# A change to a kernel

A Trainium2 kernel in Tile. Each change is traced through the code before it is run; then its result is given, and at the end why.

## The inputs

From the reference program:

~~~python
D_MODEL = 1024
BATCH = 1
SEQ = 128
DEPTH = 2
DEC_BATCH = 1
DEC_SEQ = 256
PAST_LEN = 128
GRID_W = 64
N_HEADS = 8
QK_NOPE = 64
QK_ROPE = 32
V_HEAD = 64
KV_LORA = 256
Q_LORA = 384
MLA_W = N_HEADS * V_HEAD
LRU_W = 512
LRU_BLOCKS = 8
LRU_BD = LRU_W // LRU_BLOCKS
LRU_C = 8.0
CONV_W = 4
CONV_LEFT = 2
D_FF = 2816
IN_W = Q_LORA + KV_LORA + QK_ROPE + 2 * LRU_W
IN_SPLITS = (Q_LORA, Q_LORA + KV_LORA, Q_LORA + KV_LORA + QK_ROPE, Q_LORA + KV_LORA + QK_ROPE + LRU_W)
MIX_W = MLA_W + LRU_W
N_MOD = 9
ALPHA = (2.0 * DEPTH) ** 0.25
BETA = (8.0 * DEPTH) ** -0.25
ROPE_BASE = 10000.0
ATTN_SCALE = 1.0 / math.sqrt(QK_NOPE + QK_ROPE)
Q_BLOCK = 128
LN_EPS = 1e-5
RMS_EPS = 1e-6
kernel_name = "hybrid_mla_rglru_diffusion_step"
_drawn_inputs = setup_inputs
def setup_inputs(seed: int = 0) -> dict:
    key = jax.random.key(seed)
    ks = iter(jax.random.split(key, 32))
    f32 = jnp.float32
    def nrm(shape, s):
        return jax.random.normal(next(ks), shape, f32) * s
    lam_u = jax.random.uniform(next(ks), (DEPTH, 2, LRU_W), f32, 0.9, 0.999)
    return {
        "x_prompt": nrm((BATCH, SEQ, D_MODEL), 1.0),
        "x_sample": nrm((DEC_BATCH, DEC_SEQ, D_MODEL), 1.0),
        "cache_ckv": nrm((DEC_BATCH, DEPTH, PAST_LEN, KV_LORA), 1.0),
        "cache_krope": nrm((DEC_BATCH, DEPTH, PAST_LEN, QK_ROPE), 1.0),
        "state_lru": nrm((DEC_BATCH, DEPTH, 2, LRU_W), 0.5),
        "c": nrm((DEC_BATCH, D_MODEL), 1.0),
        "c_ctx": nrm((D_MODEL,), 1.0),
        "w_mod": nrm((DEPTH, D_MODEL, N_MOD * D_MODEL), 0.5 * D_MODEL ** -0.5),
        "b_mod": nrm((DEPTH, N_MOD * D_MODEL), 0.02),
        "ln_g": 1.0 + nrm((DEPTH, 3, D_MODEL), 0.02),
        "ln_b": nrm((DEPTH, 3, D_MODEL), 0.02),
        "w_ffn_up": nrm((DEPTH, 2, D_MODEL, 2 * D_FF), D_MODEL ** -0.5),
        "w_ffn_down": nrm((DEPTH, 2, D_FF, D_MODEL), BETA * D_FF ** -0.5),
        "w_in": nrm((DEPTH, D_MODEL, IN_W), D_MODEL ** -0.5),
        "q_norm_g": 1.0 + nrm((DEPTH, Q_LORA), 0.02),
        "kv_norm_g": 1.0 + nrm((DEPTH, KV_LORA), 0.02),
        "w_uq": nrm((DEPTH, Q_LORA, N_HEADS * (QK_NOPE + QK_ROPE)), Q_LORA ** -0.5),
        "w_ukv": nrm((DEPTH, KV_LORA, N_HEADS * (QK_NOPE + V_HEAD)), KV_LORA ** -0.5),
        "conv_w": nrm((DEPTH, CONV_W, LRU_W), CONV_W ** -0.5),
        "conv_b": nrm((DEPTH, LRU_W), 0.02),
        "lru_w_a": nrm((DEPTH, 2, LRU_BLOCKS, LRU_BD, LRU_BD), LRU_BD ** -0.5),
        "lru_b_a": nrm((DEPTH, 2, LRU_W), 0.1),
        "lru_w_x": nrm((DEPTH, 2, LRU_BLOCKS, LRU_BD, LRU_BD), LRU_BD ** -0.5),
        "lru_b_x": nrm((DEPTH, 2, LRU_W), 0.1),
        "lru_lambda": jnp.log(lam_u) - jnp.log1p(-lam_u),
        "w_o": nrm((DEPTH, MIX_W, D_MODEL), BETA * MIX_W ** -0.5),
    }
def setup_inputs(seed=0):
    import zlib
    import numpy as np
    out = dict(_drawn_inputs(seed))
    spreads = {}
    factors = {'cache_ckv': 8.0,
     'cache_krope': 8.0,
     'state_lru': 6.961,
     'q_norm_g': 8.0,
     'kv_norm_g': 2.802,
     'w_uq': 4.656,
     'lru_b_a': 2.804}
    for name, (base, spread) in spreads.items():
        noise = np.random.default_rng([zlib.crc32(name.encode()), seed]).standard_normal(out[name].shape)
        drawn = base * np.exp(spread * noise) if base else spread * noise
        out[name] = __import__('jax').numpy.asarray(drawn.astype(out[name].dtype))
    for name, factor in factors.items():
        out[name] = (out[name] * factor).astype(out[name].dtype)
    return out
~~~

## The kernel

This version passes the check below. Parts that the changes do not touch are left out, as marked.

~~~python
import math
from contextlib import ExitStack
import concourse.bass as bass
import concourse.tile as tile
from concourse import mybir
from concourse.masks import make_identity
from concourse._compat import with_exitstack
F32 = mybir.dt.float32
F32R = mybir.dt.float32r
AF = mybir.ActivationFunctionType
ALU = mybir.AluOpType
AX = mybir.AxisListType
PSUM = bass.MemoryType.PSUM
P = 128
D = 1024
KD = D // P
NC_TOK = 128
NL_TOK = 256
T = NC_TOK + NL_TOK
PAST = 128
DEPTH = 2
GRID_W = 64
H = 8
DN = 64
DR = 32
DV = 64
KV = 256
QL = 384
LW = 512
NLC = LW // P
LBD = 64
LRU_C = 8.0
CONV_W = 4
DFF = 2816
NF = DFF // P
O_CQ, O_KV, O_KR, O_UX, O_UG = 0, 384, 640, 672, 1184
N_MOD = 9
WM_AHEAD = 3
PIECE_AHEAD = 150
CHAIN_AHEAD = 200
ALPHA = (2.0 * DEPTH) ** 0.25
ATTN_SCALE = 1.0 / math.sqrt(DN + DR)
LN_EPS = 1e-5
RMS_EPS = 1e-6
ROPE_BASE = 10000.0
GELU_C = math.sqrt(2.0 / math.pi)
COND = ((0, NC_TOK), (NC_TOK, T))
@with_exitstack
def hybrid_step_kernel(ctx: ExitStack, tc: tile.TileContext, A):
    nc = tc.nc
    const = ctx.enter_context(tc.tile_pool(name="const", bufs=1))
    act = ctx.enter_context(tc.tile_pool(name="act", bufs=1))
    stage = ctx.enter_context(tc.tile_pool(name="stage", bufs=3))
    split_pool = ctx.enter_context(tc.tile_pool(name="split", bufs=3))
    wmp = ctx.enter_context(tc.tile_pool(name="wmp", bufs=3))
    tmp = ctx.enter_context(tc.tile_pool(name="tmp", bufs=2))
    ps_a = ctx.enter_context(tc.tile_pool(name="ps_a", bufs=4, space=PSUM))
    ps_g = ctx.enter_context(tc.tile_pool(name="ps_g", bufs=1, space=PSUM))
    ps_m = ctx.enter_context(tc.tile_pool(name="ps_m", bufs=3, space=PSUM))
    n_ps = [0]
    def acc_tile():
        n_ps[0] += 1
        return ps_a.tile([P, 512], F32, tag="acc", name=f"acc{n_ps[0]}")
    def misc_tile():
        n_ps[0] += 1
        return ps_m.tile([P, 512], F32, tag="ms", name=f"ms{n_ps[0]}")
    ident = const.tile([P, P], F32, name="ident")
    make_identity(nc, ident)
    ones32 = const.tile([P, 32], F32, name="ones32")
    nc.vector.memset(ones32, 1.0)
    mean_w = const.tile([P, P], F32, name="mean_w")
    nc.vector.memset(mean_w, 1.0 / D)
    mhalf = const.tile([P, 4], F32, name="mhalf")
    nc.vector.memset(mhalf, -0.5)
    def selector(name, entries, n):
        t = const.tile([P, n], F32, name=name)
        nc.vector.memset(t, 0.0)
        for row, col, v in entries:
            nc.vector.memset(t[row : row + 1, col : col + 1], v)
        return t
    sel_kv = selector("sel_kv", [(0, 0, 1 / KV), (32, 0, 1 / KV)], 1)
    sel_q = selector("sel_q", [(0, 0, 1 / QL), (32, 0, 1 / QL), (64, 0, 1 / QL)], 1)
    groups = [
        [("c", A["c"].rearrange("b (r p) -> (b r) p", p=P)),
         ("c_ctx", A["c_ctx"].rearrange("(r p) -> r p", p=P)),
         ("b_mod0", A["b_mod"][0].rearrange("(r p) -> r p", p=P)),
         ("conv_w", A["conv_w"].rearrange("l k (r p) -> (l k r) p", p=P))],
        [("b_mod1", A["b_mod"][1].rearrange("(r p) -> r p", p=P)),
# ... lines 89 to 98 left out
    vec = {}
    def load_small(gi):
        rows = sum(ap.shape[0] for _, ap in groups[gi])
        nat = tmp.tile([P, P], F32, tag="nat", name=f"nat{gi}")
        r = 0
        for _, ap in groups[gi]:
            nc.sync.dma_start(nat[r : r + ap.shape[0], :], ap)
            r += ap.shape[0]
        ps = misc_tile()
        nc.tensor.transpose(ps[:, :rows], nat[:rows, :], ident[:rows, :rows])
        t = const.tile([P, rows], F32, name=f"small{gi}")
# ... lines 110 to 115 left out
    sil = const.tile([P, KD, 32], F32, name="sil")
    nc.vector.memset(sil, 0.0)
    nc.scalar.activation(sil[:, :, 0:1], vec["c_ctx"].unsqueeze(2), AF.Silu)
    nc.scalar.activation(sil[:, :, 1:2], vec["c"].unsqueeze(2), AF.Silu)
    modv = [const.tile([P, N_MOD, KD, 2], F32, name=f"modv{l}") for l in range(DEPTH)]
    class Pump:
        def __init__(self, groups):
            self.steps = []
            for gi, (mods, c0, c1) in enumerate(groups):
                nk = 2 if len(mods) * (c1 - c0) <= KD else 1
                self.steps += [(gi, mods, c0, c1, k, nk) for k in range(0, KD, nk)]
            self.tiles, self.loaded, self.done = {}, 0, 0
        def load(self, ahead):
            while self.loaded < min(len(self.steps), self.done + ahead):
                gi, mods, c0, c1, k, nk = self.steps[self.loaded]
                wm = wmp.tile([P, 2 * D], F32, tag="wm", name=f"wm{gi}_{k}")
                w = (c1 - c0) * P
                joined = len(mods) > 1 and w == D and all(x == (mods[0][0], mods[0][1] + i) for i, x in enumerate(mods))
                parts = [(mods[0], len(mods) * w)] if joined else [(x, w) for x in mods]
                o = 0
                for (l, m), n in parts:
                    src = A["w_mod"][l, k * P : (k + nk) * P, m * D + c0 * P : m * D + c0 * P + n]
                    nc.sync.dma_start(wm[:, o : o + nk * n].rearrange("p (k c) -> p k c", k=nk),
                                      src.rearrange("(k p) c -> p k c", p=P))
                    o += nk * n
                self.tiles[self.loaded] = wm
                self.loaded += 1
        def step(self, n=1):
            for _ in range(n):
                self.load(1)
                gi, mods, c0, c1, k0, nk = self.steps[self.done]
                wm = self.tiles.pop(self.done)
                nm, ncc = len(mods), c1 - c0
                n = nm * ncc * 32
                if k0 == 0:
                    self.ps = ps_g.tile([P, 512], F32, tag="gm", name=f"gm{gi}")
                wv = wm[:, : nm * nk * ncc * P].rearrange("p (m k x g i) -> p k g m x i", m=nm, k=nk, x=ncc, g=4)
                for kk in range(nk):
                    k = k0 + kk
                    for g in range(4):
                        nc.tensor.matmul(self.ps[32 * g : 32 * g + 32, :n], sil[:, k, :], wv[:, kk, g],
                                         start=(k == 0), stop=(k == KD - 1))
                self.done += 1
                if k0 + nk == KD:
                    tt = tmp.tile([P, 16, 32], F32, tag="gmt", name=f"gmt{gi}", bufs=1)
                    nc.vector.transpose(tt.rearrange("p a b -> p (a b)")[:, :n], self.ps[:, :n])
                    for i, (l, m) in enumerate(mods):
                        nc.vector.tensor_tensor(
                            modv[l][:, m, c0:c1], tt[:, i * ncc : (i + 1) * ncc, 0:2],
                            vec[f"b_mod{l}"][:, m * KD + c0 : m * KD + c1].unsqueeze(2).to_broadcast([P, ncc, 2]), op=ALU.add)
    half = KD // 2
    pump = Pump([([(0, 0), (0, 1)], 0, half), ([(0, 0), (0, 1)], half, KD)]
                + [(g, 0, KD) for g in ([(0, 2), (0, 3)], [(0, 4), (0, 5)], [(0, 6), (0, 7)], [(0, 8), (1, 0)],
                                        [(1, 1), (1, 2)], [(1, 3), (1, 4)], [(1, 5), (1, 6)], [(1, 7)], [(1, 8)])])
    X = act.tile([P, KD, T], F32, name="X")
    def h_tiles(name):
        hh = act.tile([P, KD, T], F32R, tag="hh", name=f"hh_{name}")
        hl = act.tile([P, KD, T], F32R, tag="hl", name=f"hl_{name}")
        return hh, hl
    def load_x(pool):
        xn = []
        for i in range(T // P):
            xn.append(pool.tile([P, D], F32, name=f"xn{i}"))
            nc.sync.dma_start(xn[i], A["x_prompt"][0] if i == 0 else A["x_sample"][0, (i - 1) * P : i * P])
        for c in range(KD):
            ps = acc_tile()
            for i in range(T // P):
                nc.tensor.transpose(ps[:, i * P : (i + 1) * P], xn[i][:, c * P : (c + 1) * P], ident)
            nc.scalar.mul(X[:, c, :], ps[:, :T], ALPHA)
    def split_affine(hh, hl, c, G, B):
        h32 = tmp.tile([P, T], F32, tag="t1", bufs=3, name=f"h32_{n_ps[0]}_{c}")
        for r, (t0, t1) in enumerate(COND):
            nc.scalar.activation(hh[:, c, t0:t1], X[:, c, t0:t1], AF.Identity,
                                 bias=B[:, c, r : r + 1], scale=G[:, c, r : r + 1])
            if c % 2:
                nc.scalar.activation(h32[:, t0:t1], X[:, c, t0:t1], AF.Identity,
                                     bias=B[:, c, r : r + 1], scale=G[:, c, r : r + 1])
            else:
                nc.vector.tensor_scalar(h32[:, t0:t1], X[:, c, t0:t1], G[:, c, r : r + 1], B[:, c, r : r + 1],
                                        op0=ALU.mult, op1=ALU.add)
        nc.vector.tensor_tensor(hl[:, c, :], h32, hh[:, c, :].bitcast(F32), op=ALU.subtract)
    n_w = [0]
    def load_w(parts, turn=None):
        n_w[0] += 1
        ws = stage.tile([P, 2048], F32, tag="ws", name=f"ws{n_w[0]}")
        for view, src in parts:
            nc.sync.dma_start(view(ws), src)
        if turn is not None:
            turn(ws)
        return ws
    def load_rows(w, r0, nk, c0, ncol):
        def view(t):
            return t[:, : nk * ncol].rearrange("p (k c) -> p k c", c=ncol)
        return view(load_w([(view, w[r0 : r0 + nk * P, c0 : c0 + ncol].rearrange("(k p) c -> p k c", p=P))]))
    def piece(src):
        n_w[0] += 1
        _, a, b = src.shape
        parts = []
        for tag in ("wh", "wl"):
            t = split_pool.tile([P, 1024], F32R, tag=tag, name=f"{tag}{n_w[0]}")
            parts.append(t[:, : a * b].rearrange("p (a b) -> p a b", b=b))
        with tc.high_priority(offset=PIECE_AHEAD):
            nc.scalar.copy(parts[0], src)
            nc.vector.tensor_tensor(parts[1], src, parts[0].bitcast(F32), op=ALU.subtract)
        return parts
    def mm3(ps, wh, wl, xh, xl, start, stop):
        nc.tensor.matmul(ps, wh, xh, start=start, stop=False)
        nc.tensor.matmul(ps, wh, xl, start=False, stop=False)
        nc.tensor.matmul(ps, wl, xh, start=False, stop=stop)
    def product(ps, w, col, hh, hl, nk=KD):
        wh, wl = piece(w[:, :, col : col + P])
        for k in range(nk):
            mm3(ps, wh[:, k], wl[:, k], hh[:, k, :], hl[:, k, :], k == 0, k == nk - 1)
    def rstd_columns(ps, n, eps, name):
        v = tmp.tile([P, 4], F32, tag="v4", name=f"v_{name}")
        nc.vector.tensor_scalar(v[:, :n], ps, 1.0, eps, op0=ALU.mult, op1=ALU.add)
        r = tmp.tile([P, 4], F32, tag="r4", name=f"r_{name}")
        nc.gpsimd.tensor_tensor(r[:, :n], v[:, :n], mhalf[:, :n], op=ALU.pow)
        return r
    class Residual:
        def __init__(self, name, gate):
            self.name, self.gate = name, gate
            self.sums = [tmp.tile([P, T], F32, tag=f"sum{i}", name=f"sum{i}_{name}", bufs=1) for i in range(2)]
        def add(self, c, ps):
            last = c == KD - 1
            with tc.high_priority(offset=CHAIN_AHEAD) if last else ExitStack():
# ... lines 242 to 245 left out
                if c > 0:
                    sq = tmp.tile([P, T], F32, tag="sq", name=f"sq_{self.name}_{c}", bufs=3)
# ... lines 248 to 250 left out
            if not last:
                nc.gpsimd.tensor_tensor(self.sums[0], X[:, 0, :] if c == 1 else self.sums[0], X[:, c, :], op=ALU.add)
                nc.gpsimd.tensor_tensor(self.sums[1], self.sums[1], sq, op=ALU.add)
                if c == KD - 2:
                    pa = misc_tile()
                    for j in range(2):
                        self.columns(pa, j, self.sums[j])
                    self.part = tmp.tile([P, 3, 2], F32, tag="pa", name=f"pa_{self.name}", bufs=1)
                    nc.vector.tensor_copy(self.part, pa[:, :6].rearrange("p (a b) -> p a b", b=2))
            else:
                self.tail = (X[:, c, :], sq)
        def columns(self, pt, j, src):
            for i in range(T // P):
                nc.tensor.matmul(pt[:, 2 * i + j : 2 * i + j + 1], src[:, i * P : (i + 1) * P], mean_w[:, 0:1],
                                 start=True, stop=True)
        def moments(self, broadcast):
            name = self.name
            with tc.high_priority(offset=CHAIN_AHEAD):
                pt, pm = misc_tile(), None
                self.columns(pt, 0, self.tail[0])
                if broadcast:
                    pm = misc_tile()
                    nc.tensor.matmul(pm[:, :T], mean_w, self.sums[0], start=True, stop=False)
                    nc.tensor.matmul(pm[:, :T], mean_w, self.tail[0], start=False, stop=True)
                self.columns(pt, 1, self.tail[1])
                mv = tmp.tile([P, 3, 2], F32, tag="mv", name=f"mv_{name}")
                nc.vector.tensor_tensor(mv, pt[:, :6].rearrange("p (a b) -> p a b", b=2), self.part, op=ALU.add)
                m2 = tmp.tile([P, 4], F32, tag="m2", name=f"m2_{name}")
                nc.vector.tensor_tensor(m2[:, :3], mv[:, :, 0], mv[:, :, 0], op=ALU.mult)
                nc.vector.scalar_tensor_tensor(m2[:, :3], mv[:, :, 1], LN_EPS, m2[:, :3], op0=ALU.add, op1=ALU.subtract)
                rs = tmp.tile([P, 4], F32, tag="r4", name=f"r_{name}")
                nc.gpsimd.tensor_tensor(rs[:, :3], m2[:, :3], mhalf[:, :3], op=ALU.pow)
            return pm, mv, rs
        def normalise(self):
            pm, _, rs = self.moments(True)
            pr = misc_tile()
            for i in range(3):
                nc.tensor.matmul(pr[:, i * P : (i + 1) * P], rs[:, i : i + 1].to_broadcast([P, P]), ident, start=True, stop=True)
            for c in range(KD):
                nc.vector.tensor_tensor(X[:, c, :], X[:, c, :], pm[:, :T], op=ALU.subtract)
                nc.vector.tensor_tensor(X[:, c, :], X[:, c, :], pr[:, :T], op=ALU.mult)
                yield c
    class LastResidual(Residual):
        def __init__(self, name, gate):
            super().__init__(name, gate)
            t = [wmp.tile([P, 2 * D], F32, tag="wm", name=f"last{i}") for i in range(3)]
            self.rows = [t[0][:, :D], t[0][:, D:], t[1][:, :D]]
            self.g, self.b = t[2][:, :D], t[2][:, D:]
            l = DEPTH - 1
            nc.sync.dma_start(self.g, A["ln_g"][l, 2].partition_broadcast(P))
            nc.sync.dma_start(self.b, A["ln_b"][l, 2].partition_broadcast(P))
        def add(self, c, ps):
            super().add(c, ps)
            pt = misc_tile()
            for i in range(3):
                nc.tensor.transpose(pt[:, i * P : (i + 1) * P], X[:, c, i * P : (i + 1) * P], ident)
            for i in range(3):
                (nc.vector.tensor_copy if i == 2 else nc.scalar.copy)(self.rows[i][:, c * P : (c + 1) * P], pt[:, i * P : (i + 1) * P])
        def finish(self, dsts):
            _, mv, rs = self.moments(False)
            for i, dst in enumerate(dsts):
                r = self.rows[i]
                for h in range(2):
                    s = slice(h * D // 2, (h + 1) * D // 2)
                    nc.vector.scalar_tensor_tensor(r[:, s], r[:, s], mv[:, i, 0:1], self.g[:, s], op0=ALU.subtract, op1=ALU.mult)
                    nc.vector.scalar_tensor_tensor(r[:, s], r[:, s], rs[:, i : i + 1], self.b[:, s], op0=ALU.mult, op1=ALU.add)
                    nc.sync.dma_start(dst[:, s], r[:, s])
    def boundary_vectors(l, s, nl, nm):
        g = vec["ln_g"][:, (3 * l + s) * KD : (3 * l + s + 1) * KD]
        b = vec["ln_b"][:, (3 * l + s) * KD : (3 * l + s + 1) * KD]
        gb, bb = (x.unsqueeze(2).to_broadcast([P, KD, 2]) for x in (g, b))
        G = tmp.tile([P, KD, 2], F32, tag="G", name=f"G{l}{s}")
        B = tmp.tile([P, KD, 2], F32, tag="B", name=f"B{l}{s}")
        ag = tmp.tile([P, 2, KD], F32, tag="ag", name=f"ag{l}{s}")
        nc.vector.scalar_tensor_tensor(G, modv[nl][:, nm + 1], 1.0, gb, op0=ALU.add, op1=ALU.mult)
        nc.vector.scalar_tensor_tensor(B, modv[nl][:, nm + 1], 1.0, bb, op0=ALU.add, op1=ALU.mult)
        nc.vector.tensor_tensor(B, B, modv[nl][:, nm], op=ALU.add)
        nc.vector.tensor_scalar_mul(ag[:, 0], g, ALPHA)
        nc.vector.tensor_scalar_mul(ag[:, 1], b, ALPHA)
        return G, B, ag
    def next_input(res, l, s, nl, nm, steps):
        G, B, ag = boundary_vectors(l, s, nl, nm)
        hh, hl = h_tiles(f"{nl}{nm}")
        pump.step(steps)
        for c in res.normalise():
            split_affine(hh, hl, c, G, B)
        for c in range(KD):
            nc.gpsimd.tensor_scalar(X[:, c, :], X[:, c, :], ag[:, 0, c : c + 1], ag[:, 1, c : c + 1],
                                    op0=ALU.mult, op1=ALU.add)
        return hh, hl
    def ffn(l, s, hh, hl, up_steps, down_steps, first=None, residual=Residual):
        wu, wd = A["w_ffn_up"][l, s], A["w_ffn_down"][l, s]
        with tc.tile_pool(name=f"ffn{l}{s}", bufs=1) as fp:
            gh = fp.tile([P, NF, T], F32R, name=f"gh{l}{s}")
            gl = fp.tile([P, NF, T], F32R, name=f"gl{l}{s}")
            for j in range(NF // 2):
                if j == 0 and first is not None:
                    wg, wx = first
                else:
                    wg, wx = (load_rows(wu, 0, KD, o + 2 * P * j, 2 * P) for o in (0, DFF))
                for i in range(2):
                    f = 2 * j + i
                    pg, px = acc_tile(), acc_tile()
                    product(pg[:, :T], wg, i * P, hh, hl)
                    product(px[:, :T], wx, i * P, hh, hl)
                    a = tmp.tile([P, T], F32, tag="t1", bufs=3, name=f"a{l}{s}_{f}")
                    nc.scalar.activation(a, pg[:, :T], AF.Silu)
                    nc.vector.tensor_tensor(a, a, px[:, :T], op=ALU.mult)
                    nc.scalar.copy(gh[:, f, :], a)
                    nc.vector.tensor_tensor(gl[:, f, :], a, gh[:, f, :].bitcast(F32), op=ALU.subtract)
                    if f >= 4 and up_steps:
                        pump.load(WM_AHEAD)
                        pump.step()
                        up_steps -= 1
            m = 2 if s == 0 else 8
            gate = tmp.tile([P, KD, 2], F32, tag="gate", name=f"gate{l}{s}")
            nc.vector.tensor_scalar_mul(gate, modv[l][:, m], 0.5)
            res = residual(f"f{l}{s}", gate)
            for j in range(KD // 2):
                pp = [acc_tile(), acc_tile()]
                for f0, nf in ((0, 8), (8, 8), (16, 6)):
                    w = load_rows(wd, f0 * P, nf, 2 * P * j, 2 * P)
                    if down_steps:
                        pump.load(WM_AHEAD)
                        pump.step()
                        down_steps -= 1
                    for i in range(2):
                        wh, wl = piece(w[:, :, i * P : (i + 1) * P])
                        for f in range(nf):
                            mm3(pp[i][:, :T], wh[:, f], wl[:, f],
                                gh[:, f0 + f, :], gl[:, f0 + f, :], f0 + f == 0, f0 + f == NF - 1)
                for i in range(2):
                    res.add(2 * j + i, pp[i])
        return res
    def token_scale(sq_chunks, sel, eps, name):
        st = misc_tile()
        n = len(sq_chunks)
        for g, sq in enumerate(sq_chunks):
            nc.tensor.matmul(st[32 * g : 32 * g + 32, :T], ones32, sq, start=True, stop=True)
        sb = tmp.tile([P, T], F32, tag="st", name=f"st_{name}", bufs=1)
        nc.vector.tensor_copy(sb[: 32 * n], st[: 32 * n, :T])
        pt = misc_tile()
        for i in range(3):
            nc.tensor.matmul(pt[:, i : i + 1], sb[: 32 * n, i * P : (i + 1) * P], sel[: 32 * n], start=True, stop=True)
        rs = rstd_columns(pt[:, :3], 3, eps, name)
        pr = misc_tile()
# ... lines 397 to 399 left out
    def mixer(l, hh, hl, steps):
        w_in = A["w_in"][l]
        with ExitStack() as es:
            def pool(name, **kw):
                return tc.tile_pool(name=f"{name}{l}", bufs=1, reuse_waits="tile", **kw)
            mp = es.enter_context(pool("mix"))
            kr = mp.tile([P, 512], F32, name=f"kr{l}")
            rr = mp.tile([P, T], F32, name=f"rr{l}")
            ckh = mp.tile([P, 2, 512], F32R, name=f"ckh{l}")
            ckl = mp.tile([P, 2, 512], F32R, name=f"ckl{l}")
            cqh = mp.tile([P, 3, T], F32R, name=f"cqh{l}")
            cql = mp.tile([P, 3, T], F32R, name=f"cql{l}")
            us = [mp.tile([P, T], F32, name=f"uc{l}{c}") for c in range(NLC)]
# ... lines 413 to 415 left out
            ckv = lp.tile([P, 2, 512], F32, name=f"ckv{l}")
# ... lines 417 to 424 left out
            nat = tmp.tile([P, KV], F32, tag="sq", bufs=3, name=f"cn{l}")
            nc.sync.dma_start(nat, A["cache_ckv"][0, l])
            natr = tmp.tile([P, DR], F32, tag="sq", bufs=3, name=f"crn{l}")
# ... lines 428 to 436 left out
            for j in range(2):
# ... lines 438 to 441 left out
                sq = tmp.tile([P, T], F32, tag="sq", name=f"sqkv{l}{j}", bufs=3)
# ... lines 443 to 457 left out
            ob = tmp.tile([P, KV], F32, tag="sq", name=f"ob{l}", bufs=3)
            nc.scalar.copy(ob, ps[:, :KV])
            nc.sync.dma_start(A["o_ckv"][0, l], ob)
            def turn(ws):
                v = ws[:, : KD * P].rearrange("p (k c) -> p k c", c=P)
                nc.gpsimd.tensor_copy(v[:, :, 96:112], v[:, :, 80:96])
                nc.gpsimd.tensor_copy(v[:, :, 112:128], v[:, :, 64:80])
# ... lines 465 to 469 left out
            krm = tmp.tile([P, T], F32, tag="t1", bufs=3, name=f"krm{l}")
# ... lines 471 to 477 left out
            ob = tmp.tile([P, DR], F32, tag="obr", name=f"obr{l}", bufs=1)
# ... lines 479 to 482 left out
            for j in range(3):
# ... lines 484 to 488 left out
                sq = tmp.tile([P, T], F32, tag="sq", name=f"sqq{l}{j}", bufs=3)
                nc.scalar.activation(sq, ps[:, :T], AF.Square)
                sqs.append(sq)
                h32 = tmp.tile([P, T], F32, tag="t1", bufs=3, name=f"cq32{l}{j}")
# ... lines 493 to 499 left out
            def gate_branch(c):
                if c % 2 == 0:
                    w_g[0] = load_rows(w_in, 0, KD, O_UG + c * P, 2 * P)
                ps = acc_tile()
                product(ps[:, :T], w_g[0], (c % 2) * P, hh, hl)
                s2 = tmp.tile([P, T], F32, tag="t1", bufs=3, name=f"gu{l}{c}")
                nc.scalar.activation(s2, ps[:, :T], AF.Square, scale=math.sqrt(0.044715))
                nc.vector.scalar_tensor_tensor(s2, s2, 1.0, ps[:, :T], op0=ALU.add, op1=ALU.mult)
                nc.scalar.activation(s2, s2, AF.Tanh, scale=GELU_C)
                nc.vector.scalar_tensor_tensor(s2, s2, 1.0, ps[:, :T], op0=ALU.add, op1=ALU.mult)
                nc.vector.scalar_tensor_tensor(us[c], us[c], 0.5, s2, op0=ALU.mult, op1=ALU.mult)
# ... lines 511 to 514 left out
            vt = qkv.tile([P, 4, H * DV], F32, name=f"vt{l}")
# ... lines 516 to 523 left out
            def turn_q(ws):
                v = ws[:, :1536].rearrange("p (x e) -> p x e", e=P)
                nc.gpsimd.tensor_copy(v[:, :, 96:112], v[:, :, 80:96])
                nc.gpsimd.tensor_copy(v[:, :, 112:128], v[:, :, 64:80])
            def keys(hf):
                kT[hf] = qkv.tile([P, 4, 512], F32, tag="kT", name=f"kT{l}{hf}")
                wh, wl = piece(w_kv[:, :, 0, 256 * hf : 256 * hf + 256])
                for j in range(2):
                    ps = acc_tile()
                    for k in range(2):
                        mm3(ps, wh[:, k, j * P : (j + 1) * P], wl[:, k, j * P : (j + 1) * P], ckh[:, k, :], ckl[:, k, :], k == 0, k == 1)
                    nc.vector.tensor_copy(kT[hf][0:64, 2 * j, :], ps[0:64])
                    nc.scalar.copy(kT[hf][0:64, 2 * j + 1, :], ps[64:128])
                for h in range(4):
                    nc.sync.dma_start(kT[hf][64:96, h, :], kr[64:96, :])
            def values():
                wh, wl = piece(w_kv[:, :, 1, :])
                for t in range(4):
                    ps = acc_tile()
                    for k in range(2):
                        mm3(ps, ckh[:, k, t * P : (t + 1) * P], ckl[:, k, t * P : (t + 1) * P], wh[:, k], wl[:, k], k == 0, k == 1)
                    (nc.scalar.copy if t % 2 else nc.vector.tensor_copy)(vt[:, t, :], ps)
            def queries(hf):
                qT[hf] = qkv.tile([P, 4, T], F32, tag="qT", name=f"qT{l}{hf}")
# ... lines 548 to 550 left out
                for j in range(4):
# ... lines 552 to 557 left out
                    t2 = tmp.tile([P, T], F32, tag="t1", bufs=3, name=f"qr2{l}{hf}{j}")
# ... lines 559 to 575 left out
            for hp in range(H // 2):
# ... lines 577 to 580 left out
                ops = ps_m.tile([P, 512], F32, tag="ms", name=f"pv{l}{hp}")
                pTs = []
                for e in range(2):
# ... lines 584 to 587 left out
                    mx = tmp.tile([P, 4], F32, tag="mx", name=f"mx{l}{h}")
# ... lines 589 to 592 left out
                    pr_ = sp.tile([P, 896], F32, tag="p", name=f"p{l}{h}", bufs=2)
                    sm = tmp.tile([P, 4], F32, tag="sm", name=f"sm{l}{h}")
# ... lines 595 to 601 left out
                    pT = sp.tile([P, 896], F32, tag="pT", name=f"pT{l}{h}", bufs=2)
# ... lines 603 to 624 left out
                nc.vector.tensor_tensor(ml[:, hp, :], ops[:, :T], mh[:, hp, :].bitcast(F32), op=ALU.subtract)
            pump.step(steps)
            res = Residual(f"m{l}", modv[l][:, 5])
            for j in range(KD // 2):
# ... lines 629 to 637 left out
    def conv(l, c, u, ps):
        def wk(k):
            i = (l * CONV_W + k) * NLC + c
            return vec["conv_w"][:, i : i + 1]
        nc.scalar.activation(u, ps[:, :T], AF.Identity, bias=vec["conv_b"][:, l * NLC + c : l * NLC + c + 1], scale=wk(2))
        for k in (0, 1, 3):
            s = k - 2
            for t0, t1 in COND:
                o0, o1 = max(t0, t0 - s), min(t1, t1 - s)
                nc.vector.scalar_tensor_tensor(u[:, o0:o1], ps[:, o0 + s : o1 + s], wk(k), u[:, o0:o1],
                                               op0=ALU.mult, op1=ALU.add)
    def load_gates(l):
# ... lines 650 to 657 left out
        ws = stage.tile([P, 2048], F32, tag="ws", name=f"wsg{l}")
        nc.gpsimd.memset(ws, 0.0)
        for view, src in ws_parts:
            nc.sync.dma_start(view(ws), src)
        return ws.rearrange("p (y c m) -> p y c m", y=4, c=NLC)
    def lru_steps(l, lp, gw, us):
        st = {}
        def gates(c):
            uh = lp.tile([P, T], F32R, tag="uch", name=f"uch{l}{c}")
            ul = lp.tile([P, T], F32R, tag="ucl", name=f"ucl{l}{c}")
# ... lines 668 to 670 left out
            tr, ti = (lp.tile([P, 2, T], F32, tag=n, name=f"{n}{l}{c}", bufs=2) for n in ("tr", "ti"))
# ... lines 672 to 678 left out
        def decay(c):
            tr, ti = st[c]
            av, s = (lp.tile([P, 2, T], F32, tag=n, name=f"{n}{l}{c}", bufs=b) for n, b in (("av", 1), ("s", 1)))
            for d in range(2):
                ix = (l * 2 + d) * NLC + c
                k = half_l[:, ix : ix + 1]
                nc.scalar.activation(av[:, d], tr[:, d], AF.Exp, bias=k, scale=k)
                nc.scalar.activation(tr[:, d], tr[:, d], AF.Tanh, bias=k, scale=k)
                nc.vector.scalar_tensor_tensor(ti[:, d], ti[:, d], 1.0, us[c], op0=ALU.add, op1=ALU.mult)
            nc.scalar.activation(s, av, AF.Square)
            nc.vector.scalar_tensor_tensor(tr, s, 1.0, tr, op0=ALU.add, op1=ALU.mult)
            st[c].append(av)
        def scan(c):
            tr, ti, av = st[c]
            nc.vector.tensor_tensor(ti, tr, ti, op=ALU.mult)
            for d in range(2):
                ix = (l * 2 + d) * NLC + c
                for t0, t1, init in ((0, P, 0.0), (P, T, vec["state"][:, ix : ix + 1])):
                    sl = slice(t0, t1) if d == 0 else slice(t1 - 1, t0 - 1 if t0 else None, -1)
                    nc.vector.tensor_tensor_scan(tr[:, d, sl], av[:, d, sl], ti[:, d, sl], init, op0=ALU.mult, op1=ALU.add)
                e = P - 1 if d == 0 else 0
                nc.scalar.copy(stf[:, ix : ix + 1], tr[:, d, e : e + 1])
            nc.vector.tensor_tensor(us[c], tr[:, 0], tr[:, 1], op=ALU.add)
# ... lines 702 to 717 left out
    G0 = const.tile([P, KD, 2], F32, name="G0")
    hh, hl = h_tiles("in")
    with tc.tile_pool(name="init", bufs=1, side="right", reuse_waits="tile") as ip:
        pump.load(3)
        load_x(ip)
    first = [load_rows(A["w_ffn_up"][0, 0], 0, KD, o, 2 * P) for o in (0, DFF)]
# ... lines 724 to 731 left out
    tab = const.tile([P, T], F32, name="tab")
    nc.sync.dma_start(tab, A["tab"])
    stf = const.tile([P, DEPTH * 2 * NLC], F32, name="stf")
    hb = const.tile([P, 2, 16], F32, name="hb")
    nc.vector.tensor_scalar_mul(hb[:, 0], vec["b_a"], 0.5)
    nc.vector.tensor_scalar_mul(hb[:, 1], vec["b_x"], 0.5)
    half_l = const.tile([P, 16], F32, name="half_l")
    lam = vec["lam"]
    sp_t = [const.tile([P, 16], F32, name=f"spt{i}") for i in range(4)]
# ... lines 741 to 756 left out
    for l in range(DEPTH):
        res = ffn(l, 0, hh, hl, *((8, 8) if l == 0 else (4, 0)), first=first if l == 0 else None)
        hh, hl = next_input(res, l, 0, l, 3, 4 if l == 0 else 2)
        res = mixer(l, hh, hl, 4 if l == 0 else 6 + 4)
        hh, hl = next_input(res, l, 1, l, 6, 4)
        last = l + 1 == DEPTH
        res = ffn(l, 1, hh, hl, *((0, 0) if last else (4, 8)), residual=LastResidual if last else Residual)
        if not last:
            hh, hl = next_input(res, l, 2, l + 1, 0, 4)
    res.finish([A["o_prompt"][0], A["o_sample"][0, :P], A["o_sample"][0, P:]])
    ps = misc_tile()
    nc.tensor.transpose(ps[:16, :P], stf, ident)
    so = tmp.tile([P, P], F32, tag="nat", name="so")
    nc.vector.tensor_copy(so[:16], ps[:16, :P])
    nc.sync.dma_start(A["o_state"].rearrange("b l d (r p) -> (b l d r) p", p=P), so[:16])
_INS = ["x_prompt", "x_sample", "cache_ckv", "cache_krope", "state_lru", "c", "c_ctx", "w_mod", "b_mod", "ln_g", "ln_b",
        "w_ffn_up", "w_ffn_down", "w_in", "q_norm_g", "kv_norm_g", "w_uq", "w_ukv", "conv_w", "conv_b", "lru_w_a",
        "lru_b_a", "lru_w_x", "lru_b_x", "lru_lambda", "w_o"]
_OUTS = [("o_prompt", (1, 128, 1024)), ("o_sample", (1, 256, 1024)), ("o_ckv", (1, 2, 128, 256)),
         ("o_krope", (1, 2, 128, 32)), ("o_state", (1, 2, 2, 512))]
def _constants():
# ... lines 778 to 784 left out
    tab[64:96, NC_TOK:] = np.tile(np.cos(ang).astype(np.float32).T, (2, 1))
# ... lines 786 to 789 left out
def kernel(**inputs):
# ... lines 791 to 797 left out
    data = {n: _np.ascontiguousarray(inputs[n]) for n in _INS}
    data.update(_constants())
    for name, a in data.items():
        arrays[f"in_{name}_dram"] = a
        aps[name] = nc.dram_tensor(f"in_{name}_dram", a.shape, _mybir.dt.from_np(a.dtype), kind="ExternalInput").ap()
    for name, shape in _OUTS:
        aps[name] = nc.dram_tensor(f"{name}_dram", shape, F32, kind="ExternalOutput").ap()
# ... lines 805 to 809 left out
~~~

## The check

Each version is built for the chip and then run in the instruction-level simulator with its race detector on. The run must end, and the outputs must be finite and agree with the reference within bounds. A version can fail by a data race, a semaphore race, a deadlock, NaN or inf, wrong values, a read of memory that it has not written, or a refusal by the build. The simulator fills memory that was never written with NaN and refuses most reads of bytes that still belong to an earlier tile. Tile gives a tile its slot at its first write; tiles of one tag take their slots in the order in which the code first writes them, while other ready work may be reordered; a deadlock over slots is found when the kernel is built.

## Change 1, to the kernel above

~~~diff
--- before.py
+++ after.py
@@ -45,6 +45,16 @@
 ROPE_BASE = 10000.0
 GELU_C = math.sqrt(2.0 / math.pi)
 COND = ((0, NC_TOK), (NC_TOK, T))
+H2 = KD // 2
+def by_vector(*mods):
+    return [([x], c, c + H2, True) for x in mods for c in (0, H2)]
+def by_tensor(*mods):
+    return [(list(mods), 0, KD, False)]
+PUMPED = (by_vector((0, 2), (0, 3), (0, 4), (0, 5)) + by_tensor((0, 6), (0, 7)) + by_tensor((0, 8), (1, 0))
+          + by_vector((1, 1), (1, 3), (1, 4)) + by_tensor((1, 2)) + by_tensor((1, 5), (1, 6)) + by_tensor((1, 7), (1, 8)))
+PLAN = ((range(4, 16), range(0, 4)), (range(2, 14), ()), (range(2, 2), ()), ((), ()))
+NEXT_STEPS = (3, 3, 4, 3, 3)
+MIX_STEPS = (10, 10)
 @with_exitstack
 def hybrid_step_kernel(ctx: ExitStack, tc: tile.TileContext, A):
     nc = tc.nc
@@ -70,6 +80,8 @@
     nc.vector.memset(ones32, 1.0)
     mean_w = const.tile([P, P], F32, name="mean_w")
     nc.vector.memset(mean_w, 1.0 / D)
+    zeros = const.tile([P, 6], F32, name="zeros")
+    nc.vector.memset(zeros, 0.0)
     mhalf = const.tile([P, 4], F32, name="mhalf")
     nc.vector.memset(mhalf, -0.5)
     def selector(name, entries, n):
@@ -117,17 +129,21 @@
     nc.vector.memset(sil, 0.0)
     nc.scalar.activation(sil[:, :, 0:1], vec["c_ctx"].unsqueeze(2), AF.Silu)
     nc.scalar.activation(sil[:, :, 1:2], vec["c"].unsqueeze(2), AF.Silu)
+    rows = const.tile([P, 2, 32], F32, name="rows")
+    nc.vector.memset(rows, 0.0)
+    for r in range(2):
+        nc.vector.memset(rows[:, r, r : r + 1], 1.0)
     modv = [const.tile([P, N_MOD, KD, 2], F32, name=f"modv{l}") for l in range(DEPTH)]
     class Pump:
         def __init__(self, groups):
             self.steps = []
-            for gi, (mods, c0, c1) in enumerate(groups):
-                nk = 2 if len(mods) * (c1 - c0) <= KD else 1
-                self.steps += [(gi, mods, c0, c1, k, nk) for k in range(0, KD, nk)]
-            self.tiles, self.loaded, self.done = {}, 0, 0
+            for gi, (mods, c0, c1, vector) in enumerate(groups):
+                nk = 2 * KD // (len(mods) * (c1 - c0))
+                self.steps += [(gi, mods, c0, c1, k, nk, vector) for k in range(0, KD, nk)]
+            self.tiles, self.loaded, self.done, self.ready = {}, 0, 0, None
         def load(self, ahead):
             while self.loaded < min(len(self.steps), self.done + ahead):
-                gi, mods, c0, c1, k, nk = self.steps[self.loaded]
+                gi, mods, c0, c1, k, nk, _ = self.steps[self.loaded]
                 wm = wmp.tile([P, 2 * D], F32, tag="wm", name=f"wm{gi}_{k}")
                 w = (c1 - c0) * P
                 joined = len(mods) > 1 and w == D and all(x == (mods[0][0], mods[0][1] + i) for i, x in enumerate(mods))
@@ -142,31 +158,58 @@
                 self.loaded += 1
         def step(self, n=1):
             for _ in range(n):
+                self.finish()
                 self.load(1)
-                gi, mods, c0, c1, k0, nk = self.steps[self.done]
+                gi, mods, c0, c1, k0, nk, vector = self.steps[self.done]
                 wm = self.tiles.pop(self.done)
                 nm, ncc = len(mods), c1 - c0
-                n = nm * ncc * 32
+                w = nm * ncc * P
                 if k0 == 0:
-                    self.ps = ps_g.tile([P, 512], F32, tag="gm", name=f"gm{gi}")
-                wv = wm[:, : nm * nk * ncc * P].rearrange("p (m k x g i) -> p k g m x i", m=nm, k=nk, x=ncc, g=4)
-                for kk in range(nk):
-                    k = k0 + kk
-                    for g in range(4):
-                        nc.tensor.matmul(self.ps[32 * g : 32 * g + 32, :n], sil[:, k, :], wv[:, kk, g],
-                                         start=(k == 0), stop=(k == KD - 1))
+                    self.ps, self.fresh, self.sum = ps_g.tile([P, 512], F32, tag="gm", name=f"gm{gi}"), True, None
+                if vector:
+                    self.add_vector(gi, wm[:, : nk * w].rearrange("p (k c) -> p k c", k=nk), k0)
+                else:
+                    wv = wm[:, : nk * w].rearrange("p (m k c) -> p k m c", m=nm, k=nk)
+                    for kk in range(nk):
+                        self.add_tensor(sil[:, k0 + kk, :], wv[:, kk].rearrange("p m (x g i) -> p g m x i", g=4, i=32),
+                                        self.sum is None and k0 + kk == KD - 1)
                 self.done += 1
                 if k0 + nk == KD:
-                    tt = tmp.tile([P, 16, 32], F32, tag="gmt", name=f"gmt{gi}", bufs=1)
-                    nc.vector.transpose(tt.rearrange("p a b -> p (a b)")[:, :n], self.ps[:, :n])
-                    for i, (l, m) in enumerate(mods):
-                        nc.vector.tensor_tensor(
-                            modv[l][:, m, c0:c1], tt[:, i * ncc : (i + 1) * ncc, 0:2],
-                            vec[f"b_mod{l}"][:, m * KD + c0 : m * KD + c1].unsqueeze(2).to_broadcast([P, ncc, 2]), op=ALU.add)
+                    self.ready = (gi, mods, c0, c1)
+                    if not vector:
+                        self.finish()
+        def finish(self):
+            if self.ready is None:
+                return
+            gi, mods, c0, c1 = self.ready
+            nm, ncc, self.ready = len(mods), c1 - c0, None
+            if self.sum is not None:
+                for r in range(2):
+                    self.add_tensor(rows[:, r], self.sum[:, r].rearrange("p (m x g i) -> p g m x i", m=nm, g=4, i=32), r == 1)
+            for i, (l, m) in enumerate(mods):
+                tt = tmp.tile([P, ncc, 32], F32, tag="gmt", name=f"gmt{gi}{i}", bufs=1)
+                nc.vector.transpose(tt.rearrange("p a b -> p (a b)"), self.ps[:, i * ncc * 32 : (i + 1) * ncc * 32])
+                nc.vector.tensor_tensor(
+                    modv[l][:, m, c0:c1], tt[:, :, 0:2],
+                    vec[f"b_mod{l}"][:, m * KD + c0 : m * KD + c1].unsqueeze(2).to_broadcast([P, ncc, 2]), op=ALU.add)
+        def add_tensor(self, lhsT, wv, stop):
+            n = wv.shape[2] * wv.shape[3] * 32
+            for g in range(4):
+                nc.tensor.matmul(self.ps[32 * g : 32 * g + 32, :n], lhsT, wv[:, g], start=self.fresh, stop=stop)
+            self.fresh = False
+        def add_vector(self, gi, wv, k0):
+            first = self.sum is None
+            if first:
+                self.sum = tmp.tile([P, 2, wv.shape[2]], F32, tag="gsum", name=f"gsum{gi}", bufs=1)
+            for kk in range(wv.shape[1]):
+                for r in range(2):
+                    s = sil[:, k0 + kk, r : r + 1]
+                    if first and kk == 0:
+                        nc.vector.tensor_scalar_mul(self.sum[:, r], wv[:, kk], s)
+                    else:
+                        nc.vector.scalar_tensor_tensor(self.sum[:, r], wv[:, kk], s, self.sum[:, r], op0=ALU.mult, op1=ALU.add)
     half = KD // 2
-    pump = Pump([([(0, 0), (0, 1)], 0, half), ([(0, 0), (0, 1)], half, KD)]
-                + [(g, 0, KD) for g in ([(0, 2), (0, 3)], [(0, 4), (0, 5)], [(0, 6), (0, 7)], [(0, 8), (1, 0)],
-                                        [(1, 1), (1, 2)], [(1, 3), (1, 4)], [(1, 5), (1, 6)], [(1, 7)], [(1, 8)])])
+    pump = Pump([([(0, 0), (0, 1)], c, c + half, False) for c in (0, half)] + PUMPED)
     X = act.tile([P, KD, T], F32, name="X")
     def h_tiles(name):
         hh = act.tile([P, KD, T], F32R, tag="hh", name=f"hh_{name}")
@@ -233,6 +276,7 @@
         nc.gpsimd.tensor_tensor(r[:, :n], v[:, :n], mhalf[:, :n], op=ALU.pow)
         return r
     class Residual:
+        broadcast = True
         def __init__(self, name, gate):
             self.name, self.gate = name, gate
             self.sums = [tmp.tile([P, T], F32, tag=f"sum{i}", name=f"sum{i}_{name}", bufs=1) for i in range(2)]
@@ -252,38 +296,36 @@
                 nc.gpsimd.tensor_tensor(self.sums[0], X[:, 0, :] if c == 1 else self.sums[0], X[:, c, :], op=ALU.add)
                 nc.gpsimd.tensor_tensor(self.sums[1], self.sums[1], sq, op=ALU.add)
                 if c == KD - 2:
-                    pa = misc_tile()
+                    self.pt = misc_tile()
+                    nc.tensor.matmul(self.pt[:, :6], mean_w, zeros, start=True, stop=False)
                     for j in range(2):
-                        self.columns(pa, j, self.sums[j])
-                    self.part = tmp.tile([P, 3, 2], F32, tag="pa", name=f"pa_{self.name}", bufs=1)
-                    nc.vector.tensor_copy(self.part, pa[:, :6].rearrange("p (a b) -> p a b", b=2))
+                        self.columns(j, self.sums[j])
+                    if self.broadcast:
+                        self.pm = misc_tile()
+                        nc.tensor.matmul(self.pm[:, :T], mean_w, self.sums[0], start=True, stop=False)
             else:
                 self.tail = (X[:, c, :], sq)
-        def columns(self, pt, j, src):
+        def columns(self, j, src, stop=False):
             for i in range(T // P):
-                nc.tensor.matmul(pt[:, 2 * i + j : 2 * i + j + 1], src[:, i * P : (i + 1) * P], mean_w[:, 0:1],
-                                 start=True, stop=True)
-        def moments(self, broadcast):
+                nc.tensor.matmul(self.pt[:, 2 * i + j : 2 * i + j + 1], src[:, i * P : (i + 1) * P], mean_w[:, 0:1],
+                                 start=False, stop=stop and i == T // P - 1)
+        def moments(self):
             name = self.name
             with tc.high_priority(offset=CHAIN_AHEAD):
-                pt, pm = misc_tile(), None
-                self.columns(pt, 0, self.tail[0])
-                if broadcast:
-                    pm = misc_tile()
-                    nc.tensor.matmul(pm[:, :T], mean_w, self.sums[0], start=True, stop=False)
-                    nc.tensor.matmul(pm[:, :T], mean_w, self.tail[0], start=False, stop=True)
-                self.columns(pt, 1, self.tail[1])
-                mv = tmp.tile([P, 3, 2], F32, tag="mv", name=f"mv_{name}")
-                nc.vector.tensor_tensor(mv, pt[:, :6].rearrange("p (a b) -> p a b", b=2), self.part, op=ALU.add)
+                self.columns(0, self.tail[0])
+                self.columns(1, self.tail[1], stop=True)
+                if self.broadcast:
+                    nc.tensor.matmul(self.pm[:, :T], mean_w, self.tail[0], start=False, stop=True)
+                mv = self.pt[:, :6].rearrange("p (a b) -> p a b", b=2)
                 m2 = tmp.tile([P, 4], F32, tag="m2", name=f"m2_{name}")
-                nc.vector.tensor_tensor(m2[:, :3], mv[:, :, 0], mv[:, :, 0], op=ALU.mult)
+                nc.scalar.activation(m2[:, :3], mv[:, :, 0], AF.Square)
                 nc.vector.scalar_tensor_tensor(m2[:, :3], mv[:, :, 1], LN_EPS, m2[:, :3], op0=ALU.add, op1=ALU.subtract)
                 rs = tmp.tile([P, 4], F32, tag="r4", name=f"r_{name}")
                 nc.gpsimd.tensor_tensor(rs[:, :3], m2[:, :3], mhalf[:, :3], op=ALU.pow)
-            return pm, mv, rs
+            return mv, rs
         def normalise(self):
-            pm, _, rs = self.moments(True)
-            pr = misc_tile()
+            _, rs = self.moments()
+            pm, pr = self.pm, misc_tile()
             for i in range(3):
                 nc.tensor.matmul(pr[:, i * P : (i + 1) * P], rs[:, i : i + 1].to_broadcast([P, P]), ident, start=True, stop=True)
             for c in range(KD):
@@ -291,6 +333,7 @@
                 nc.vector.tensor_tensor(X[:, c, :], X[:, c, :], pr[:, :T], op=ALU.mult)
                 yield c
     class LastResidual(Residual):
+        broadcast = False
         def __init__(self, name, gate):
             super().__init__(name, gate)
             t = [wmp.tile([P, 2 * D], F32, tag="wm", name=f"last{i}") for i in range(3)]
@@ -307,12 +350,14 @@
             for i in range(3):
                 (nc.vector.tensor_copy if i == 2 else nc.scalar.copy)(self.rows[i][:, c * P : (c + 1) * P], pt[:, i * P : (i + 1) * P])
         def finish(self, dsts):
-            _, mv, rs = self.moments(False)
+            mv, rs = self.moments()
+            mean = tmp.tile([P, 4], F32, tag="v4", name=f"mean_{self.name}")
+            nc.vector.tensor_copy(mean[:, :3], mv[:, :, 0])
             for i, dst in enumerate(dsts):
                 r = self.rows[i]
                 for h in range(2):
                     s = slice(h * D // 2, (h + 1) * D // 2)
-                    nc.vector.scalar_tensor_tensor(r[:, s], r[:, s], mv[:, i, 0:1], self.g[:, s], op0=ALU.subtract, op1=ALU.mult)
+                    nc.vector.scalar_tensor_tensor(r[:, s], r[:, s], mean[:, i : i + 1], self.g[:, s], op0=ALU.subtract, op1=ALU.mult)
                     nc.vector.scalar_tensor_tensor(r[:, s], r[:, s], rs[:, i : i + 1], self.b[:, s], op0=ALU.mult, op1=ALU.add)
                     nc.sync.dma_start(dst[:, s], r[:, s])
     def boundary_vectors(l, s, nl, nm):
@@ -329,9 +374,10 @@
         nc.vector.tensor_scalar_mul(ag[:, 1], b, ALPHA)
         return G, B, ag
     def next_input(res, l, s, nl, nm, steps):
+        pump.step(steps)
+        pump.finish()
         G, B, ag = boundary_vectors(l, s, nl, nm)
         hh, hl = h_tiles(f"{nl}{nm}")
-        pump.step(steps)
         for c in res.normalise():
             split_affine(hh, hl, c, G, B)
         for c in range(KD):
@@ -358,11 +404,11 @@
                     nc.vector.tensor_tensor(a, a, px[:, :T], op=ALU.mult)
                     nc.scalar.copy(gh[:, f, :], a)
                     nc.vector.tensor_tensor(gl[:, f, :], a, gh[:, f, :].bitcast(F32), op=ALU.subtract)
-                    if f >= 4 and up_steps:
+                    if f in up_steps:
                         pump.load(WM_AHEAD)
                         pump.step()
-                        up_steps -= 1
             m = 2 if s == 0 else 8
+            pump.finish()
             gate = tmp.tile([P, KD, 2], F32, tag="gate", name=f"gate{l}{s}")
             nc.vector.tensor_scalar_mul(gate, modv[l][:, m], 0.5)
             res = residual(f"f{l}{s}", gate)
@@ -370,10 +416,9 @@
                 pp = [acc_tile(), acc_tile()]
                 for f0, nf in ((0, 8), (8, 8), (16, 6)):
                     w = load_rows(wd, f0 * P, nf, 2 * P * j, 2 * P)
-                    if down_steps:
+                    if 3 * j + f0 // 8 in down_steps:
                         pump.load(WM_AHEAD)
                         pump.step()
-                        down_steps -= 1
                     for i in range(2):
                         wh, wl = piece(w[:, :, i * P : (i + 1) * P])
                         for f in range(nf):
@@ -387,7 +432,7 @@
         n = len(sq_chunks)
         for g, sq in enumerate(sq_chunks):
             nc.tensor.matmul(st[32 * g : 32 * g + 32, :T], ones32, sq, start=True, stop=True)
-        sb = tmp.tile([P, T], F32, tag="st", name=f"st_{name}", bufs=1)
+        sb = tmp.tile([P, T], F32, tag="sum0", name=f"st_{name}", bufs=1)
         nc.vector.tensor_copy(sb[: 32 * n], st[: 32 * n, :T])
         pt = misc_tile()
         for i in range(3):
@@ -624,6 +669,7 @@
                 nc.scalar.copy(mh[:, hp, :], ops[:, :T])
                 nc.vector.tensor_tensor(ml[:, hp, :], ops[:, :T], mh[:, hp, :].bitcast(F32), op=ALU.subtract)
             pump.step(steps)
+            pump.finish()
             res = Residual(f"m{l}", modv[l][:, 5])
             for j in range(KD // 2):
                 w = load_rows(A["w_o"][l], 0, KD, 2 * P * j, 2 * P)
@@ -755,14 +801,14 @@
     nc.vector.tensor_tensor(half_l, half_l, na, op=ALU.add)
     nc.vector.tensor_scalar_mul(half_l, half_l, -0.5 * LRU_C)
     for l in range(DEPTH):
-        res = ffn(l, 0, hh, hl, *((8, 8) if l == 0 else (4, 0)), first=first if l == 0 else None)
-        hh, hl = next_input(res, l, 0, l, 3, 4 if l == 0 else 2)
-        res = mixer(l, hh, hl, 4 if l == 0 else 6 + 4)
-        hh, hl = next_input(res, l, 1, l, 6, 4)
         last = l + 1 == DEPTH
-        res = ffn(l, 1, hh, hl, *((0, 0) if last else (4, 8)), residual=LastResidual if last else Residual)
+        res = ffn(l, 0, hh, hl, *PLAN[2 * l], first=first if l == 0 else None)
+        hh, hl = next_input(res, l, 0, l, 3, NEXT_STEPS[3 * l])
+        res = mixer(l, hh, hl, MIX_STEPS[l])
+        hh, hl = next_input(res, l, 1, l, 6, NEXT_STEPS[3 * l + 1])
+        res = ffn(l, 1, hh, hl, *PLAN[2 * l + 1], residual=LastResidual if last else Residual)
         if not last:
-            hh, hl = next_input(res, l, 2, l + 1, 0, 4)
+            hh, hl = next_input(res, l, 2, l + 1, 0, NEXT_STEPS[2])
     res.finish([A["o_prompt"][0], A["o_sample"][0, :P], A["o_sample"][0, P:]])
     ps = misc_tile()
     nc.tensor.transpose(ps[:16, :P], stf, ident)
~~~

### Trace

1. Hunks in order.
 - Module constants `H2`, `PUMPED`, `PLAN`, `NEXT_STEPS` and `MIX_STEPS` define the order of modulation groups and where pump steps run.
 - `zeros` [128,6] and `rows` [128,2,32] are new const tiles.
 - `Pump` gains vector groups: tag `gsum` [128,2,512] with bufs=1, a deferred `finish`, `add_tensor`, `add_vector`. `gmt` shrinks to [128,ncc,32].
 - `Residual` keeps `self.pt` and `self.pm` (tag `ms`) open from c=6 into `moments`. Tag `pa` and tile `mv` go, and a ScalarE Square reads PSUM.
 - `LastResidual.finish` copies the mean into a `v4` tile.
 - `next_input` steps and finishes the pump before `boundary_vectors`.
 - `ffn` tests membership of step ranges; `finish` is also called before the ffn gate and before the mixer's `Residual`.
 - `token_scale` moves `st` to tag `sum0`.
 - The main loop passes the new plans.

2. Do the step counts fit? `nk = 2 * KD // (len(mods) * (c1 - c0))`. The opening groups have 2*4 columns, so nk=2 and 4 steps each, 8 in all. Vector groups have nk=4 and 2 steps. A by_tensor pair has nk=1 and 8 steps; `(1, 2)` alone has nk=2 and 4 steps. `PUMPED` therefore has 16+8+8+12+4+8+8 = 64 steps. The plan runs 12+4, 3, 10, 3, 12, 4, 0, 3, 10, 3 = 64. The old list also had 64 after its first 8 and its printed calls summed to 64, so the left-out start runs 8. The counts agree.

3. Is each modulation vector written before its reader? Counting after the opening 8:
 - Step 12 ends (0,2), (0,3), (0,4); `pump.finish()` precedes the gate on m=2. Step 16 ends (0,5), flushed by the `finish` at the next step.
 - `next_input(l=0, nm=3)` reads 3 and 4. The mixer ends at 29 and its Residual reads (0,5).
 - (0,6), (0,7) end at 24. `next_input(nm=6)` reaches 32, which ends (0,8), (1,0), before the second ffn reads m=8.
 - Step 44 ends (1,1), (1,3), (1,4); step 48 ends (1,2). The next input needs (1,0), (1,1), and the ffn needs (1,2).
 - Step 56 ends (1,5), (1,6); the mixer ends at 61. Step 64 ends (1,7), (1,8), before `boundary_vectors` there.
 Every reader follows its writer because the step call now stands above `boundary_vectors`.

4. Does the loaded layout match? A vector group has w=512 and nk=4. The DMA fills `wm[:, 0:2048]` as (k c), and `rearrange("p (k c) -> p k c", k=nk)` reads the same. The opening groups write two parts of 1024, read as (m k c). A joined pair has nk=1 and n=2048, so (k c) equals (m k c). `(1, 2)` has m=1 and two k rows of 1024. All 2048 columns are written in each case.

5. Is the vector sum correct and initialised? On the first trip `first and kk == 0` makes both r=0 and r=1 write by `tensor_scalar_mul`. kk=1..3 and the second step (k0=4) accumulate. The last trip reads k=7. In `finish`, `rows[:, r]` has ones only in column r, after a memset to 0, so output row r of each quadrant receives the sum over partitions of `sum[:, r]` and row 1-r receives 0. r=0 starts and r=1 accumulates. Rows 2..31 become zero. This matches the `sil` layout, c_ctx in 0 and c in 1.

6. Does `self.fresh` clear a sibling's bits? It stays True for all four g and falls after the loop. Each g writes partitions 32g..32g+31, and the Trainium skill's PSUM page gives the zero region as bank times written quadrants, so the four starts are separate. `n = wv.shape[2] * wv.shape[3] * 32` is m*x*32: 128 for vector groups, 256 at opening, 512 for pairs, at most one bank.

7. Could state be lost by the deferral? `step` calls `finish()` before reassigning `self.ps` and `self.sum`. A mid-group `pump.finish()` sees `self.ready` None and returns. After a tensor group `self.sum` is None, so no stray matmul runs. `gsum`, `gmt` and `gm` with one slot each have their last reader traced before the next tile's first write, which leaves no slot cycle.

8. Transpose: `self.ps[:, i*ncc*32 : (i+1)*ncc*32]` goes to [128, ncc*32] in 32x32 blocks. tt[32g+i, x, j] holds row j of feature x*128+32g+i, and `tt[:, :, 0:2]` picks the two conditions. All PSUM source bytes were written.

9. The shared accumulation in `self.pt`. The `zeros` matmul with start=True writes columns 0..5 on 128 partitions and sets their bits. Six `columns` matmuls at c=6 and six in `moments` use start=False and add. Could a start in the bank clear them? `self.pm` is another tile and so another bank; nothing else starts in `pt`. The only stop falls on column 5; the PSUM page says the last flag has no observable effect on hardware. Could the scheduler raise the high-priority tail matmuls above the zeros matmul? They overlap its columns, so the tracked write-after-write holds. For `pm`, the tail adds onto `sums[0]` in the same columns, likewise ordered.

10. Slots of `ms` (3). A normal Residual holds pt and pm from c=6; `pr` is the third. Pump tiles use `ps_g` and products use `acc`. LastResidual has `broadcast = False`, so it holds pt plus the rotating transposes of c=6 and c=7, which their copies release. No cycle forms. The inner part of `add` is partly left out, but its unchanged lines sit outside the hunk's new tiles.

11. Operand legality. `nc.scalar.activation(m2[:, :3], mv[:, :, 0], AF.Square)` reads fp32 PSUM, which ScalarE may do. The following `scalar_tensor_tensor` has one PSUM input and SBUF m2. GpSimd `pow` reads only SBUF. `mean[:, :3]` is copied before use, and columns 0..2 alone are read. `rs` and `mean` are SBUF pointers.

12. Tag `sum0` for `st`: [128,384], the same shape as the sums. First writes run Residual f, the mixer's st tiles, Residual m. The final printed reads of `sums[0]` (columns and pm at c=6) precede the mixer; the printed reads of `sb` are the three matmuls. Lines 397 to 399 are left out. No holder spans a later writer.

13. LastResidual takes three `wm` slots after step 64 consumed every pump tile. Space grows by 4096+256+24 and shrinks by 1024+1536 and the small `pa` and `mv`, under 2 KiB; a total cannot be formed.

14. Forecast: every count, writer and slot closes on a printed line. The riskiest new access is the start=False accumulation of `columns` into `self.pt`, closed by `nc.tensor.matmul(self.pt[:, :6], mean_w, zeros, start=True, stop=False)`. A pass is expected; what remains is the unformed space total.

Verdict before the run: it passes the check (chance of passing: 84 in 100).

### Result

The version passed the check.

## Why change 1 passed

A near version read memory that it had not written, or went out of bounds:

~~~text
RuntimeError: Attempt to read data for sbuf tensor modv1_122 (id: 18) accessed memory that's uninitialized
~~~

From that version to this one:

~~~diff
--- before.py
+++ after.py
@@ -54,5 +54,5 @@
           + by_vector((1, 1), (1, 3), (1, 4)) + by_tensor((1, 2)) + by_tensor((1, 5), (1, 6)) + by_tensor((1, 7), (1, 8)))
 PLAN = ((range(4, 16), range(0, 4)), (range(2, 14), ()), (range(2, 2), ()), ((), ()))
-NEXT_STEPS = (3, 3, 3, 3, 3)
+NEXT_STEPS = (3, 3, 4, 3, 3)
 MIX_STEPS = (10, 10)
 @with_exitstack
~~~

The tightest place is `modv1` at the layer-1 gate, `nc.vector.tensor_scalar_mul(gate, modv[l][:, m], 0.5)` with m = 2. After the 8 opening steps, group `by_tensor((1, 2))` has `nk = 2 * KD // (len(mods) * (c1 - c0))` = 2, so it takes steps 45 to 48. The calls before that gate give 12 + 4, 3, 10, 3, 12 and then `NEXT_STEPS[2]`. `PLAN[2]` is `range(2, 2)` with `()`, so this ffn adds none. With 4 the sum is 48: the last k arrives, `self.ready` is set, and since this is a tensor group `step` itself calls `self.finish()` under `if not vector:`, which writes the column before the gate.

The near version has 3, hence 47. `finish` returns at `if self.ready is None`, nothing has written m = 2, and the gate reads `modv1` bare. The message names `modv1_122` but no column; (1, 2) is the likely one, as the first short reader in code order. That version also ends at 63 steps, leaving (1, 7) and (1, 8) unwritten. The rule comes from the code, confirmed by the message: a group's vector exists only after its last step and a finish. Other readers have slack, as layer 0's m = 2 does (its group ends at step 4 and its gate stands after 12), or meet their count exactly, as (1, 7) and (1, 8) do at 64.

On a chip. No chip run of this version is shown, and a pass in the simulator leaves that open.

The trace in hindsight. Step 3 decided it: its boundaries 12, 16, 24, 32, 44, 48, 56, 61 and 64 recount correctly, and step 2's 64 holds for both lists. Step 3's closing reason is false: "Every reader follows its writer because the step call now stands above `boundary_vectors`". The near version has that call too and failed. Only layer 1's nm = 6 reader needs it, since (1, 7) ends at step 64; the gates rest on step counts, m = 2 of layer 1 on `NEXT_STEPS[2]` = 4. The final step named another access as riskiest, though step 3's exact 48 was tighter. The 8 opening steps in step 2 rested on left-out lines, and steps 10 and 12 touched some. The pass settles the space doubt of step 13 for the build.

To carry over. When a hand-written plan advances a group loader, total the steps up to each reader and compare with the group's last step; a group one step short at its reader is not yet written there, even if a later step completes it. Check readers whose own phase adds no steps first.
